# Hybrid trunk layer with S5, attention and gated MLP branches plus feed-forward

A Trainium2 kernel in Tile, and a series of changes to it. Each change is traced through the code, then its result is given.

The kernel walks a fixed plan of 536 weight units; each unit is loaded into a `raw` tile, split by ScalarE and VectorE into `hi` and `lo` parts, and multiplied by TensorE in three float32r products per tile pair. `manual_schedule` keeps PE, DVE, Activation and SP in code order, while Pool work is left to the scheduler. `run_T`, `run_N` and `run_last` accumulate in `ps_mm`; the first two queue evacuations in `late`, which `flush()` issues when their slot number comes due, and `run_last` evacuates at once. Between units, `pump()` advances generator tasks such as `norm1_sums`, `s5_run`, `attention` and `gmlp` under a DVE-time credit, and a `BAR` ends a task's turn for that unit. Most activations share the 32 slots of tag `a4`, and Tile adds all semaphores from the order of accesses in the code.

## The inputs

The reference program's inputs, by name, type and shape:

~~~text
x: float32 [1, 256, 2048]
norm1_g: float32 [1, 2048]
w_in: float32 [1, 2048, 12288]
b_gate: float32 [1, 3, 2048]
gm_norm_g: float32 [1, 1024]
gm_w_s: float32 [1, 8, 128, 128]
gm_b_s: float32 [1, 8, 128]
s5_lambda_re: float32 [1, 64, 64]
s5_lambda_im: float32 [1, 64, 64]
s5_log_dt: float32 [1, 64]
s5_b_re: float32 [1, 64, 64, 16]
s5_b_im: float32 [1, 64, 64, 16]
s5_c_re: float32 [1, 64, 16, 64]
s5_c_im: float32 [1, 64, 16, 64]
s5_d: float32 [1, 1024]
s5_w_glu: float32 [1, 1024, 1024]
s5_b_glu: float32 [1, 1024]
w_branch: float32 [1, 3, 1024, 2048]
w_out: float32 [1, 2048, 2048]
norm2_g: float32 [1, 2048]
w_mlp_in: float32 [1, 2048, 8192]
w_mlp_out: float32 [1, 8192, 2048]
final_g: float32 [2048]
~~~

## The kernel

This version passes the check below.

~~~python
import math
from contextlib import ExitStack
import numpy as np
import concourse.bass as bass
import concourse.tile as tile
from concourse import mybir
from concourse._compat import with_exitstack
F32 = mybir.dt.float32
F32R = mybir.dt.float32r
I32 = mybir.dt.int32
AF = mybir.ActivationFunctionType
ALU = mybir.AluOpType
AX = mybir.AxisListType
P = 128
D = 2048
T = 256
NT = T // P
KT = D // P
MIX = 1024
MT = MIX // P
FF = 8192
NPAIR = 32
EPS = 1e-6
NACT = 32
NRAW = 4
MANUAL = [getattr(mybir.EngineType, n) for n in ("PE", "DVE", "Activation", "SP")]
UNIT_NS = 2560.0
NCRED = 2
MAGIC = 12582912.0
C_G1, C_G2, C_BG, C_GM, C_D, C_GLU = 0, 16, 32, 80, 88, 96
NCOLS = 104
class Split:
    def __init__(self, ctx, nkt, name):
        self.ctx, self.name = ctx, name
        self.t = [None] * (nkt // 2)
    def pair(self, i):
        if self.t[i] is None:
            self.t[i] = self.ctx.a4([P, 2, 2, T], F32R, f"{self.name}{i}")
        return self.t[i]
    def hi(self, kt):
        return self.pair(kt // 2)[:, kt % 2, 0, :]
    def lo(self, kt):
        return self.pair(kt // 2)[:, kt % 2, 1, :]
class Ctx:
    pass
class Metered:
    def __init__(self, eng):
        self.eng, self.spent = eng, 0.0
    def __getattr__(self, name):
        fn = getattr(self.eng, name)
        def call(*a, **kw):
            o = kw.get("out", a[0] if a else None)
            n = 1
            for d in o.shape[1:]:
                n *= d
            if name == "tensor_reduce":
                n = 16
            fast = name in ("tensor_scalar", "memset", "tensor_copy")
            self.spent += (180 if n <= 128 else 65) + n * (0.52 if fast else 1.042)
            return fn(*a, **kw)
        return call
@with_exitstack
def hybrid_trunk(
    ctx: ExitStack,
    tc: tile.TileContext,
    x: bass.AP,
    w_in: bass.AP,
    w_br: bass.AP,
    w_out: bass.AP,
    w_glu: bass.AP,
    w_m1: bass.AP,
    w_m2: bass.AP,
    cols: bass.AP,
    final_g: bass.AP,
    gm_ws: bass.AP,
    gm_bs: bass.AP,
    s5_par: bass.AP,
    s5_b: bass.AP,
    s5_c: bass.AP,
    out: bass.AP,
):
    nc = tc.nc
    V, S, G, PE = Metered(nc.vector), nc.scalar, nc.gpsimd, nc.tensor
    ctx.enter_context(tc.manual_schedule(engines=set(MANUAL)))
    const = ctx.enter_context(tc.tile_pool(name="const", bufs=1))
    acts = ctx.enter_context(tc.tile_pool(name="acts", bufs=NACT))
    wraw = ctx.enter_context(tc.tile_pool(name="wraw", bufs=NRAW))
    whi = ctx.enter_context(tc.tile_pool(name="whi", bufs=4))
    wlo = ctx.enter_context(tc.tile_pool(name="wlo", bufs=4))
    s5w = ctx.enter_context(tc.tile_pool(name="s5w", bufs=2))
    dram = ctx.enter_context(tc.tile_pool(name="dram", bufs=1, space=bass.MemoryType.DRAM))
    ps_mm = ctx.enter_context(tc.tile_pool(name="ps_mm", bufs=4, space=bass.MemoryType.PSUM))
    ps_sd = ctx.enter_context(tc.tile_pool(name="ps_sd", bufs=4, space=bass.MemoryType.PSUM))
    env = Ctx()
    def a4(shape, dt, name):
        return acts.tile(shape, dt, tag="a4", name=name)
    env.a4 = a4
    def cst(shape, name, dt=F32):
        return const.tile(shape, dt, tag=name, name=name)
    def t2k(shape, name):
        return s5w.tile(shape, F32, tag="t2k", name=name)
    def side(name):
        return ps_sd.tile([P, 512], F32, tag="sd", name=name)
    units = []
    def add_units(src, g, k0, k1):
        r = []
        for ku in range(k0, k1):
            r.append(len(units))
            units.append(src[g, ku])
        return r
    plan = []
    for kind, i, g in (("s5", 0, 4), ("s5", 1, 5), ("q", 0, 6), ("k", 0, 8), ("v", 0, 10),
                       ("q", 1, 7), ("k", 1, 9), ("v", 1, 11),
                       ("vg", 0, 2), ("vg", 1, 3), ("u", 0, 0), ("u", 1, 1)):
        plan.append((kind, i, add_units(w_in, g, 0, 8)))
    for d in range(4):
        for n in (2, 0):
            plan.append((f"gate{n}", d, add_units(w_in, 12 + 4 * n + d, 0, 8)))
            plan.append((f"br{n}", d, add_units(w_br[n], d, 0, 4)))
    for d in range(4):
        plan.append(("gate1", d, add_units(w_in, 12 + 4 + d, 0, 8)))
    for i in range(2):
        plan.append(("glu", i, add_units(w_glu, i, 0, 4)))
    for d in range(4):
        plan.append(("br1", d, add_units(w_br[1], d, 0, 4)))
    for i in range(4):
        plan.append(("out", i, add_units(w_out, i, 0, 8)))
    for q in range(4):
        for i in range(4):
            plan.append(("m1", (q, i), add_units(w_m1, 4 * q + i, 0, 8)))
        for i in range(4):
            plan.append(("m2", (q, i), add_units(w_m2, i, 8 * q, 8 * q + 8)))
    raws, loaded = [], {}
    def dma_to(n):
        while len(raws) <= min(n, len(units) - 1):
            u = len(raws)
            raw = wraw.tile([P, 2, 512], F32, tag="raw", name=f"raw{u}")
            nc.sync.dma_start(raw, units[u])
            raws.append(raw)
    nconv = [0]
    def conv_to(n, parts=1):
        while nconv[0] <= min(n, len(units) - 1):
            u = nconv[0]
            dma_to(u)
            raw = raws[u]
            raws[u] = None
            if u >= len(units) - 4:
                hi, lo = (a4([P, 2, 512], F32R, f"{n_}{u}") for n_ in ("hi", "lo"))
            else:
                hi = whi.tile([P, 2, 512], F32R, tag="hi", name=f"hi{u}")
                lo = wlo.tile([P, 2, 512], F32R, tag="lo", name=f"lo{u}")
            w = 2 // parts
            for j in range(parts):
                k = slice(j * w, j * w + w)
                S.copy(hi[:, k, :], raw[:, k, :])
                V.tensor_sub(lo[:, k, :], raw[:, k, :], hi[:, k, :].bitcast(F32))
            loaded[u] = (hi, lo)
            nconv[0] += 1
    BAR = "bar"
    tasks = []
    credit = [0.0]
    def pump():
        credit[0] = min(credit[0] + UNIT_NS - V.spent, NCRED * UNIT_NS)
        V.spent = 0.0
        for ent in list(tasks):
            while credit[0] > V.spent:
                try:
                    c = next(ent[1])
                except StopIteration:
                    tasks.remove(ent)
                    break
                if c == BAR:
                    break
    def drain(name):
        for ent in list(tasks):
            if ent[0] == name:
                for _ in ent[1]:
                    pass
                tasks.remove(ent)
    def spawn(name, gen, front=True):
        tasks.insert(0 if front else len(tasks), (name, gen))
    slot = [0]
    late = []
    def flush():
        while late and late[0][0] <= slot[0]:
            late.pop(0)[1]()
    def begin_unit(u, lead):
        dma_to(u + 5)
        conv_to(u + lead)
        flush()
        return loaded.pop(u)
    def end_unit():
        pump()
        slot[0] += 1
    def run_T(us, src, evac, lead=3, mid=None, delay=1):
        ps = [ps_mm.tile([P, 2, T], F32, tag="mm", name=f"mm{us[0]}_{b}") for b in range(2)]
        nk = len(us)
        for i, u in enumerate(us):
            hi, lo = begin_unit(u, lead)
            for nb in range(4):
                po = ps[nb // 2][:, nb % 2, :]
                for k in range(2):
                    kt = 2 * i + k
                    wh = hi[:, k, nb * P:(nb + 1) * P]
                    PE.matmul(po, lhsT=wh, rhs=src.hi(kt), start=kt == 0 and nb % 2 == 0, stop=False)
                    PE.matmul(po, lhsT=wh, rhs=src.lo(kt), start=False, stop=False)
                if nb == 1 and mid is not None:
                    mid(i)
            for nb in range(4):
                po = ps[nb // 2][:, nb % 2, :]
                for k in range(2):
                    kt = 2 * i + k
                    PE.matmul(po, lhsT=lo[:, k, nb * P:(nb + 1) * P], rhs=src.hi(kt), start=False,
                              stop=kt == 2 * nk - 1 and nb % 2 == 1)
            if i == nk - 1:
                for b in range(2):
                    late.append((slot[0] + delay, lambda b=b: evac(b, ps[b])))
                flush()
            end_unit()
    def run_N(us, src, evac):
        ps = [ps_mm.tile([P, 512], F32, tag="mm", name=f"mm{us[0]}_{tt}") for tt in range(NT)]
        nk = len(us)
        for i, u in enumerate(us):
            hi, lo = begin_unit(u, 3)
            for part in range(2):
                for tt in range(NT):
                    for k in range(2):
                        kt = 2 * i + k
                        xh = src.hi(kt)[:, tt * P:(tt + 1) * P]
                        xl = src.lo(kt)[:, tt * P:(tt + 1) * P]
                        if part == 0:
                            PE.matmul(ps[tt], lhsT=xh, rhs=hi[:, k, :], start=kt == 0, stop=False)
                            PE.matmul(ps[tt], lhsT=xl, rhs=hi[:, k, :], start=False, stop=False)
                        else:
                            PE.matmul(ps[tt], lhsT=xh, rhs=lo[:, k, :], start=False,
                                      stop=kt == 2 * nk - 1)
            if i == nk - 1:
                for tt in range(NT):
                    late.append((slot[0] + 1, lambda tt=tt: evac(tt, ps[tt])))
            end_unit()
    def run_last(us, src, evac):
        w = []
        nk = len(us)
        for tt, c0, c1 in ((0, 0, 512), (1, 0, 256), (1, 256, 512)):
            ps = ps_mm.tile([P, 512], F32, tag="mm", name=f"mml{tt}_{c0}")
            po = ps[:, 0:c1 - c0]
            for kt in range(2 * nk):
                if kt % 2 == 0 and tt == 0:
                    w.append(begin_unit(us[kt // 2], 5))
                    slot[0] += 1
                hi, lo = (t[:, kt % 2, c0:c1] for t in w[kt // 2])
                xh = src.hi(kt)[:, tt * P:(tt + 1) * P]
                xl = src.lo(kt)[:, tt * P:(tt + 1) * P]
                PE.matmul(po, lhsT=xh, rhs=hi, start=kt == 0, stop=False)
                PE.matmul(po, lhsT=xh, rhs=lo, start=False, stop=False)
                PE.matmul(po, lhsT=xl, rhs=hi, start=False, stop=kt == 2 * nk - 1)
            evac(tt, c0, c1, po)
    def inv_rms(ss, n, name):
        w = ss.shape[1]
        s = cst([P, w], name + "_s")
        V.tensor_reduce(out=s, in_=ss, axis=AX.X, op=ALU.add)
        V.tensor_scalar(out=s, in0=s, scalar1=1.0 / n, scalar2=EPS, op0=ALU.mult, op1=ALU.add)
        r = cst([P, w], name + "_r")
        G.tensor_tensor(r, s, mhalf[:, 0:w], ALU.pow)
        return r
    def sumsq(src, acc, junk):
        S.activation(junk, src, AF.Square, accum_out=acc)
    def split1(dst, kt, src):
        S.copy(dst.hi(kt), src)
        V.tensor_sub(dst.lo(kt), src, dst.hi(kt).bitcast(F32))
    def split2(dst, i, src):
        t = dst.pair(i)
        S.copy(t[:, :, 0, :], src)
        V.tensor_sub(t[:, :, 1, :], src, t[:, :, 0, :].bitcast(F32))
    def transposes(chunk, half, name):
        pts = []
        for j in range(2):
            pt = side(f"{name}_{j}")
            for tt in range(NT):
                PE.transpose(pt[:, tt * P:(tt + 1) * P],
                             chunk[:, tt, (2 * half + j) * P:(2 * half + j + 1) * P], ident)
            pts.append(pt)
        return pts
    def split_scaled(pts, dst, kt0, gcol):
        for j, pt in enumerate(pts):
            kt = kt0 + j
            sc = colv[:, gcol + kt:gcol + kt + 1]
            S.activation(dst.hi(kt), pt[:, :T], AF.Copy, scale=sc)
            V.scalar_tensor_tensor(out=dst.lo(kt), in0=pt[:, :T], scalar=sc,
                                   in1=dst.hi(kt).bitcast(F32), op0=ALU.mult, op1=ALU.subtract)
    xt = [a4([P, NT, 512], F32, f"x{c}") for c in range(4)]
    def load_x(c, lo=0, hi=512):
        nc.sync.dma_start(xt[c][:, :, lo:hi],
                          x[:, c * 512 + lo:c * 512 + hi].rearrange("(a p) c -> p a c", p=P))
    load_x(0, 0, 256)
    dma_to(0)
    load_x(0, 256, 512)
    dma_to(1)
    load_x(1)
    dma_to(2)
    load_x(2)
    dma_to(3)
    load_x(3)
    mhalf = cst([P, NT], "mhalf")
    V.memset(mhalf, -0.5)
    S.copy(cst([P, NT], "warm"), mhalf)
    colv = cst([P, NCOLS], "colv")
    S.dma_start(colv, cols)
    par = cst([P, 3, NPAIR], "par")
    S.dma_start(par, s5_par)
    ones = cst([P, P], "ones")
    G.memset(ones, 1.0)
    ident = cst([P, P], "ident")
    G.affine_select(out=ident, in_=ones, pattern=[[1, P]], compare_op=ALU.is_equal,
                    fill=0.0, base=0, channel_multiplier=-1)
    nones = cst([P, P], "nones")
    G.memset(nones, -1.0)
    ntri = cst([P, P], "ntri")
    G.affine_select(out=ntri, in_=nones, pattern=[[-1, P]], compare_op=ALU.is_gt,
                    fill=0.0, base=0, channel_multiplier=1)
    xs = Split(env, KT, "xs")
    ss1 = cst([P, NT, 4], "ss1")
    ssv = cst([P, NT, 2], "ssv")
    ss2 = cst([P, NT, 4], "ss2")
    ss3 = cst([P, NT, 5], "ss3")
    V.memset(ss3, 0.0)
    rbc = cst([P, T], "rbc")
    r1 = []
    def x_half(i):
        c, half = divmod(i, 2)
        pt = transposes(xt[c], half, f"xt{i}")
        split_scaled(pt, xs, 2 * i, C_G1)
    def norm1_sums():
        for c in range(4):
            for tt in range(NT):
                sumsq(xt[c][:, tt, :], ss1[:, tt, c:c + 1], xt[c][:, tt, :])
            yield BAR
        yield from norm1_rows()
    def norm1_rows():
        r1.append(inv_rms(ss1, D, "r1"))
        yield BAR
        diag = [t2k([P, P], f"diag{tt}") for tt in range(NT)]
        for tt in range(NT):
            V.tensor_scalar(out=diag[tt], in0=ident, scalar1=r1[0][:, tt:tt + 1], scalar2=None, op0=ALU.mult)
        yield BAR
        pr = side("prow")
        for tt in range(NT):
            PE.matmul(pr[:, tt * P:(tt + 1) * P], lhsT=ones, rhs=diag[tt], start=True, stop=True)
        yield BAR
        S.copy(rbc, pr[:, :T])
    s5x = [a4([P, 4, T], F32, f"s5x{i}") for i in range(2)]
    gs = Split(env, MT, "gs")
    ud = dram.tile([P, MT, 2, T], F32R, name="ud")
    bd = dram.tile([P, MT, 2, 2 * P], F32R, name="bd")
    st = {}
    def s5_split_b():
        for i in range(2):
            br = a4([P, 4, 2 * P], F32, f"br{i}")
            S.dma_start(br, s5_b[:, 4 * i:4 * i + 4])
            yield BAR
            yield BAR
            hi = a4([P, 4, 2 * P], F32R, f"bh{i}")
            lo = a4([P, 4, 2 * P], F32R, f"bl{i}")
            S.copy(hi, br)
            V.tensor_sub(lo, br, hi.bitcast(F32))
            yield 1135
            yield BAR
            G.dma_start(bd[:, 4 * i:4 * i + 4, 0, :], hi)
            G.dma_start(bd[:, 4 * i:4 * i + 4, 1, :], lo)
    def s5_split_u(i):
        hi = a4([P, 4, T], F32R, f"uh{i}")
        lo = a4([P, 4, T], F32R, f"ul{i}")
        S.copy(hi, s5x[i])
        V.tensor_sub(lo, s5x[i], hi.bitcast(F32))
        yield 1135
        yield BAR
        G.dma_start(ud[:, 4 * i:4 * i + 4, 0, :], hi)
        G.dma_start(ud[:, 4 * i:4 * i + 4, 1, :], lo)
    def dve_exp(dst, src, name):
        sh = list(src.shape)
        def tmp(n, dt=F32):
            return s5w.tile(sh, dt, tag="e" + n, name=f"{name}_{n}", bufs=1)
        xc, n, r, p, n1 = tmp("x"), tmp("n"), tmp("r"), tmp("p"), tmp("m")
        V.tensor_scalar(out=xc, in0=src, scalar1=-104.0, scalar2=89.0, op0=ALU.max, op1=ALU.min)
        V.tensor_scalar(out=n, in0=xc, scalar1=1.4426950408889634, scalar2=MAGIC, op0=ALU.mult, op1=ALU.add)
        V.tensor_scalar(out=n, in0=n, scalar1=-MAGIC, scalar2=None, op0=ALU.add)
        V.scalar_tensor_tensor(out=r, in0=n, scalar=-0.693359375, in1=xc, op0=ALU.mult, op1=ALU.add)
        V.scalar_tensor_tensor(out=r, in0=n, scalar=2.12194440e-4, in1=r, op0=ALU.mult, op1=ALU.add)
        yield 500
        V.tensor_scalar(out=p, in0=r, scalar1=1.0 / 5040, scalar2=None, op0=ALU.mult)
        for f in (720, 120, 24, 6, 2, 1):
            V.scalar_tensor_tensor(out=p, in0=p, scalar=1.0 / f, in1=r, op0=ALU.add, op1=ALU.mult)
        V.tensor_scalar(out=p, in0=p, scalar1=1.0, scalar2=None, op0=ALU.add)
        yield 800
        V.tensor_scalar(out=n1, in0=n, scalar1=0.5, scalar2=MAGIC, op0=ALU.mult, op1=ALU.add)
        V.tensor_scalar(out=n1, in0=n1, scalar1=-MAGIC, scalar2=None, op0=ALU.add)
        V.tensor_sub(n, n, n1)
        for i, m in enumerate((n1, n)):
            e = tmp(f"i{i}", I32)
            V.tensor_scalar(out=e, in0=m, scalar1=8388608.0, scalar2=127.0 * 8388608.0,
                            op0=ALU.mult, op1=ALU.add)
            V.tensor_mul(p if i == 0 else dst, p, e.bitcast(F32))
        yield 700
    def s5_prep():
        lre, lim, ldt = par[:, 0, :], par[:, 1, :], par[:, 2, :]
        sh = [P, NPAIR]
        def tl(n):
            return cst(sh, "s5_" + n)
        dt, mag, a, b = tl("dt"), tl("mag"), tl("a"), tl("b")
        yield from dve_exp(dt, ldt, "edt")
        V.tensor_mul(a, lre, dt)
        yield from dve_exp(mag, a, "emag")
        V.tensor_mul(a, lim, dt)
        V.tensor_scalar(out=b, in0=a, scalar1=0.15915494309189535, scalar2=MAGIC, op0=ALU.mult, op1=ALU.add)
        V.tensor_scalar(out=b, in0=b, scalar1=-MAGIC, scalar2=None, op0=ALU.add)
        for c in (-6.28125, -0.0019350051879882812, -3.019916050561733e-07):
            V.scalar_tensor_tensor(out=a, in0=b, scalar=c, in1=a, op0=ALU.mult, op1=ALU.add)
        V.tensor_scalar(out=a, in0=a, scalar1=-3.1415925, scalar2=3.1415925, op0=ALU.max, op1=ALU.min)
        cs = cst([P, 2, NPAIR], "s5_cs")
        sh_ = tl("shalf")
        yield 700
        yield BAR
        S.activation(cs[:, 1, :], a, AF.Sin)
        S.activation(sh_, a, AF.Sin, scale=0.5)
        yield BAR
        V.tensor_mul(sh_, sh_, sh_)
        V.tensor_scalar(out=cs[:, 0, :], in0=sh_, scalar1=-2.0, scalar2=1.0, op0=ALU.mult, op1=ALU.add)
        nre, nim, den = tl("nre"), tl("nim"), tl("den")
        V.tensor_mul(nre, mag, cs[:, 0, :])
        V.tensor_scalar(out=nre, in0=nre, scalar1=-1.0, scalar2=None, op0=ALU.add)
        V.tensor_mul(nim, mag, cs[:, 1, :])
        V.tensor_mul(den, lre, lre)
        V.tensor_mul(a, lim, lim)
        V.tensor_add(den, den, a)
        V.reciprocal(den, den)
        yield 1000
        kre, kim = tl("kre"), tl("kim")
        V.tensor_mul(kre, nre, lre)
        V.tensor_mul(a, nim, lim)
        V.tensor_add(kre, kre, a)
        V.tensor_mul(kre, kre, den)
        V.tensor_mul(kim, nim, lre)
        V.tensor_mul(a, nre, lim)
        V.tensor_sub(kim, kim, a)
        V.tensor_mul(kim, kim, den)
        yield 800
        e1 = a4([P, 2, NPAIR, 16], F32, "e1")
        e16 = a4([P, 2, NPAIR, 8], F32, "e16")
        t1 = s5w.tile([P, 2, NPAIR, 8], F32, tag="T1", name="et1", bufs=1)
        t2 = s5w.tile([P, 2, NPAIR, 8], F32, tag="T2", name="et2", bufs=1)
        def unit_len():
            V.tensor_mul(t1[:, :, :, 0], cs, cs)
            V.tensor_add(a, t1[:, 0, :, 0], t1[:, 1, :, 0])
            V.tensor_scalar(out=a, in0=a, scalar1=-0.5, scalar2=1.5, op0=ALU.mult, op1=ALU.add)
            V.tensor_mul(cs, cs, a[:, None, :].to_broadcast([P, 2, NPAIR]))
        unit_len()
        for e, ms in ((e1, (1, 2, 4, 8)), (e16, (1, 2, 4))):
            V.memset(e[:, 0, :, 0:1], 1.0)
            V.memset(e[:, 1, :, 0:1], 0.0)
            for m in ms:
                bc = [P, 2, NPAIR, m]
                v1, v2, e0 = t1[:, :, :, 0:m], t2[:, :, :, 0:m], e[:, :, :, 0:m]
                V.tensor_mul(v1, e0, cs[:, 0:1, :, None].to_broadcast(bc))
                V.tensor_mul(v2, e0, cs[:, 1:2, :, None].to_broadcast(bc))
                V.tensor_sub(e[:, 0, :, m:2 * m], v1[:, 0], v2[:, 1])
                V.tensor_add(e[:, 1, :, m:2 * m], v1[:, 1], v2[:, 0])
                yield 300 + 100 * m
                b2 = [P, 2, NPAIR]
                u1, u2 = t1[:, :, :, 0], t2[:, :, :, 0]
                V.tensor_mul(u1, cs, cs[:, 0:1, :].to_broadcast(b2))
                V.tensor_mul(u2, cs, cs[:, 1:2, :].to_broadcast(b2))
                V.tensor_sub(cs[:, 0, :], u1[:, 0], u2[:, 1])
                V.tensor_add(cs[:, 1, :], u1[:, 1], u2[:, 0])
                unit_len()
                yield 900
        st.update(mag=mag, kre=kre, kim=kim, e1=e1, e16=e16, e128=cs)
    def s5_run():
        mag, kre, kim, e1, e16, e128 = (st[n] for n in ("mag", "kre", "kim", "e1", "e16", "e128"))
        bu_of, cks, cts, st_of, bs_of, tab, py, pbs, tmp = {}, {}, {}, {}, {}, {}, {}, {}, {}
        bdv = bd.rearrange("(i p) h s c -> p h s i c", p=32)
        udv = ud.rearrange("(i p) h s c -> p h s i c", p=32)
        def stack(ch):
            h, c = divmod(ch, 2)
            bs = s5w.tile([P, 2, 2 * P], F32R, tag="bs", name=f"bs{ch}")
            su = s5w.tile([P, 2, T], F32R, tag="su", name=f"su{ch}")
            for blk in range(3):
                rows = slice(32 * blk, 32 * blk + 32)
                G.dma_start(bs[rows], bdv[:, h, blk % 2, 2 * c:2 * c + 2])
                G.dma_start(su[rows], udv[:, h, blk // 2, 2 * c:2 * c + 2])
            bs_of[ch], st_of[ch] = bs, su
            if c == 1:
                ct = s5w.tile([P, 2, 4, 32], F32, tag="ct", name=f"ct{h}", bufs=1)
                S.dma_start(ct, s5_c[:, h])
                cts[h] = ct
        def bu_mm(ch):
            su, bs = st_of.pop(ch), bs_of.pop(ch)
            pbs[ch] = []
            for j in range(2):
                pb = side(f"pb{ch}_{j}")
                for ri in range(2):
                    PE.matmul(pb[:, ri * T:(ri + 1) * T], lhsT=bs[0:96, j, ri * P:(ri + 1) * P],
                              rhs=su[0:96, j, :], start=True, stop=True)
                pbs[ch].append(pb)
        def bu_evac(ch):
            bu = a4([P, 2, 2, T], F32, f"bu{ch}")
            for j, pb in enumerate(pbs.pop(ch)):
                S.copy(bu[:, :, j, :], pb.rearrange("p (r t) -> p r t", r=2))
            bu_of[ch] = bu
        def make_ck(h):
            ct = cts.pop(h)
            ck = s5w.tile([P, 2, 4, 32], F32, tag="ck", name=f"ck{h}")
            u1 = s5w.tile([P, 2, 4, 32], F32, tag="T1", name=f"cu1_{h}", bufs=1)
            u2 = s5w.tile([P, 2, 4, 32], F32, tag="T2", name=f"cu2_{h}", bufs=1)
            js = slice(4 * h, 4 * h + 4)
            bc = [P, 2, 4, 32]
            V.tensor_mul(u1, ct, kre[:, None, js, None].to_broadcast(bc))
            V.tensor_mul(u2, ct, kim[:, None, js, None].to_broadcast(bc))
            V.tensor_sub(ck[:, 0], u1[:, 0], u2[:, 1])
            f = "p j c -> p (j c)"
            V.scalar_tensor_tensor(out=ck[:, 1].rearrange(f), in0=u1[:, 1].rearrange(f), scalar=-1.0,
                                   in1=u2[:, 0].rearrange(f), op0=ALU.mult, op1=ALU.subtract)
            cks[h] = ck
        def table_a(ch):
            j0 = 2 * ch
            cs = tab[ch] = a4([P, 2, 2, T], F32, f"cs{ch}")
            t1 = s5w.tile([P, 2, 2, P], F32, tag="T1", name=f"tt1_{ch}", bufs=1)
            t2 = s5w.tile([P, 2, 2, P], F32, tag="T2", name=f"tt2_{ch}", bufs=1)
            bc = [P, 2, 8, 16]
            def hi_(ri):
                return e16[:, ri, j0:j0 + 2, :, None].to_broadcast(bc)
            def lo_(ri):
                return e1[:, ri, j0:j0 + 2, None, :].to_broadcast(bc)
            def v4(t, ri):
                return t[:, ri].rearrange("p j (a b) -> p j a b", a=8)
            for ri in range(2):
                V.tensor_mul(v4(t1, ri), hi_(0), lo_(ri))
                V.tensor_mul(v4(t2, ri), hi_(1), lo_(ri))
                yield 670
            V.tensor_sub(cs[:, 0, :, 0:P], t1[:, 0], t2[:, 1])
            V.tensor_add(cs[:, 1, :, 0:P], t1[:, 1], t2[:, 0])
            yield 670
        def table_b(ch):
            cs = tab[ch]
            m = tmp[ch] = t2k([P, 2, 2, P], f"td{ch}")
            for j in range(2):
                jj = 2 * ch + j
                for ri in range(2):
                    S.activation(m[:, ri, j, :], cs[:, 1, j, 0:P], AF.Copy, scale=e128[:, 1 - ri, jj:jj + 1])
        def table_c(ch):
            cs, m = tab[ch], tmp.pop(ch)
            for j in range(2):
                jj = 2 * ch + j
                for ri in range(2):
                    V.scalar_tensor_tensor(out=cs[:, ri, j, P:T], in0=cs[:, 0, j, 0:P],
                                           scalar=e128[:, ri, jj:jj + 1], in1=m[:, ri, j, :],
                                           op0=ALU.mult, op1=ALU.add if ri else ALU.subtract)
                yield 400
        def rotate(cs, z, sign):
            t1 = s5w.tile([P, 2, 2, T], F32, tag="T1", name="rt1", bufs=1)
            t2 = s5w.tile([P, 2, 2, T], F32, tag="T2", name="rt2", bufs=1)
            f1 = "p r j t -> p r (j t)"
            bc = [P, 2, 2 * T]
            csf = cs.rearrange(f1)
            zf = z.rearrange(f1)
            V.tensor_mul(t1.rearrange(f1), zf, csf[:, 0:1, :].to_broadcast(bc))
            yield 1135
            V.tensor_mul(t2.rearrange(f1), zf, csf[:, 1:2, :].to_broadcast(bc))
            yield 1135
            if sign > 0:
                V.tensor_sub(z[:, 0], t1[:, 0], t2[:, 1])
                yield 600
                V.tensor_add(z[:, 1], t1[:, 1], t2[:, 0])
                yield 600
            else:
                V.tensor_add(z[:, 0], t1[:, 0], t2[:, 1])
                yield 600
                V.tensor_sub(z[:, 1], t1[:, 1], t2[:, 0])
                yield 600
        def y_mm(h):
            py[h] = side(f"py{h}")
            s = [bu_of.pop(2 * h + c) for c in range(2)]
            for ri in range(2):
                for i in range(4):
                    PE.matmul(py[h][32 * i:32 * i + 32, :T], lhsT=cks[h][:, ri, i, :],
                              rhs=s[i // 2][:, ri, i % 2, :], start=ri == 0, stop=ri == 1,
                              tile_position=(0, 32 * i))
        def y_evac(h):
            y = s5x[h // 4][:, h % 4, :]
            V.scalar_tensor_tensor(out=y, in0=y, scalar=colv[:, C_D + h:C_D + h + 1],
                                   in1=py.pop(h)[:, :T], op0=ALU.mult, op1=ALU.add)
            S.activation(y, y, AF.Gelu_apprx_tanh)
            yield 0
        stack(0)
        yield from table_a(0)
        yield BAR
        stack(1)
        table_b(0)
        yield BAR
        bu_mm(0)
        yield from table_c(0)
        yield BAR
        bu_evac(0)
        for ch in range(16):
            yield BAR
            if ch + 2 < 16:
                stack(ch + 2)
            if ch + 1 < 16:
                bu_mm(ch + 1)
            if ch > 0 and ch % 2 == 0:
                y_mm(ch // 2 - 1)
            yield BAR
            if ch + 1 < 16:
                bu_evac(ch + 1)
            if ch > 0 and ch % 2 == 0:
                yield from y_evac(ch // 2 - 1)
            yield from rotate(tab[ch], bu_of[ch], -1)
            if ch + 1 < 16:
                yield from table_a(ch + 1)
            for j in range(2):
                jj = 2 * ch + j
                for ri in range(2):
                    z = bu_of[ch][:, ri, j, :]
                    V.tensor_tensor_scan(out=z, data0=mag[:, jj:jj + 1].to_broadcast([P, T]), data1=z,
                                         initial=0.0, op0=ALU.mult, op1=ALU.add)
                yield 700
            if ch + 1 < 16:
                table_b(ch + 1)
            yield from rotate(tab.pop(ch), bu_of[ch], 1)
            if ch % 2 == 0:
                make_ck(ch // 2)
                yield 1200
            if ch + 1 < 16:
                yield from table_c(ch + 1)
        yield BAR
        yield BAR
        y_mm(7)
        yield BAR
        yield from y_evac(7)
        yield BAR
        for i in range(4):
            split2(gs, i, s5x[i // 2][:, 2 * (i % 2):2 * (i % 2) + 2, :])
            yield 0
    qT, kT, vN = [None, None], [None, None], [None, None]
    yc = Split(env, MT, "yc")
    def attention(half):
        scale = 1.0 / math.sqrt(P)
        fl = "p e b t -> p (e b t)"
        for hb in (2 * half, 2 * half + 1):
            hs = (2 * hb, 2 * hb + 1)
            pz = []
            for h in hs:
                q, k = qT[h // 4][:, h % 4, :], kT[h // 4][:, h % 4, :]
                p = side(f"pz{h}")
                PE.matmul(p[:, 0:T], lhsT=k[:, 0:P], rhs=q, start=True, stop=True)
                PE.matmul(p[:, T:T + P], lhsT=k[:, P:T], rhs=q[:, P:T], start=True, stop=True)
                pz.append(p)
            yield BAR
            za = a4([P, 2, 3, P], F32, f"za{hb}")
            le = a4([P, 2, 3, P], F32, f"le{hb}")
            for e in range(2):
                S.activation(za[:, e].rearrange("p b t -> p (b t)"), pz[e][:, 0:T + P], AF.Copy, scale=scale)
                G.affine_select(out=za[:, e, 0:3:2, :], in_=za[:, e, 0:3:2, :], pattern=[[0, 2], [1, P]],
                                compare_op=ALU.is_gt, fill=-1e30, base=0, channel_multiplier=-1)
            yield BAR
            sp = a4([P, 2, 3, P], F32, f"sp{hb}")
            zf, lf, sf = za.rearrange(fl), le.rearrange(fl), sp.rearrange(fl)
            S.activation(lf, zf, AF.Abs)
            S.activation(lf, lf, AF.Exp, scale=-1.0)
            S.activation(lf, lf, AF.Ln, bias=1.0)
            yield BAR
            yield BAR
            V.scalar_tensor_tensor(out=sf, in0=zf, scalar=0.0, in1=lf, op0=ALU.max, op1=ALU.add)
            V.scalar_tensor_tensor(out=zf, in0=zf, scalar=0.0, in1=lf, op0=ALU.min, op1=ALU.subtract)
            yield 1700
            yield BAR
            pcs = []
            for e, h in enumerate(hs):
                pc = side(f"pc{h}")
                PE.matmul(pc[:, 0:T], lhsT=ntri, rhs=sp[:, e, 0:2, :].rearrange("p b t -> p (b t)"),
                          start=True, stop=False)
                PE.matmul(pc[:, P:T], lhsT=nones, rhs=sp[:, e, 2, :], start=False, stop=True)
                PE.matmul(pc[:, T:T + P], lhsT=ntri, rhs=sp[:, e, 2, :], start=True, stop=True)
                pcs.append(pc)
            yield BAR
            for e in range(2):
                V.tensor_add(le[:, e].rearrange("p b t -> p (b t)"), pcs[e][:, 0:T + P],
                             za[:, e].rearrange("p b t -> p (b t)"))
            S.activation(lf, lf, AF.Exp)
            yield 1000
            yield BAR
            v = vN[hb // 2]
            pys = []
            for e, h in enumerate(hs):
                p = side(f"pyc{h}")
                c0 = (h % 4) * P
                PE.matmul(p[:, 0:T], lhsT=v[:, 0, c0:c0 + P],
                          rhs=le[:, e, 0:2, :].rearrange("p b t -> p (b t)"), start=True, stop=False)
                PE.matmul(p[:, P:T], lhsT=v[:, 1, c0:c0 + P], rhs=le[:, e, 2, :], start=False, stop=True)
                pys.append(p)
            yield BAR
            for e, h in enumerate(hs):
                split1(yc, h, pys[e][:, 0:T])
            yield 700
    uT, vg = [None, None], [None, None]
    ya = Split(env, MT, "ya")
    gm = {}
    def gmlp_load():
        ws = a4([P, MT, P], F32, "ws")
        S.dma_start(ws, gm_ws)
        bs = a4([P, MT, P], F32, "bs")
        S.dma_start(bs, gm_bs.partition_broadcast(P))
        gm.update(ws=ws, bs=bs)
    def gmlp():
        ws, bs = gm["ws"], gm["bs"]
        G.affine_select(out=ws, in_=ws, pattern=[[0, MT], [1, P]], compare_op=ALU.is_ge, fill=0.0,
                        base=0, channel_multiplier=-1)
        rv = inv_rms(ssv, MIX, "rv")
        yield 200
        yield BAR
        for g in range(2):
            for tt in range(NT):
                V.tensor_scalar(out=vg[g][:, tt, :], in0=vg[g][:, tt, :], scalar1=rv[:, tt:tt + 1],
                                scalar2=None, op0=ALU.mult)
            yield 700
        yield BAR
        while "u" not in gm:
            yield BAR
        for i in range(MT // 2):
            pm = side(f"pm{i}")
            pv = pm.rearrange("p (g c t) -> p g c t", g=2, c=NT)
            for e in range(2):
                g = 2 * i + e
                c0 = (g % 4) * P
                for c in range(NT):
                    PE.matmul(pv[:, e, c, :], lhsT=vg[g // 4][:, c, c0:c0 + P], rhs=ws[:, g, :],
                              start=True, stop=True)
            yield BAR
            m = t2k([P, 2, T], f"gmix{i}")
            for e in range(2):
                g = 2 * i + e
                V.scalar_tensor_tensor(out=m[:, e, :].rearrange("p (c t) -> p c t", c=NT), in0=pv[:, e],
                                       scalar=colv[:, C_GM + g:C_GM + g + 1],
                                       in1=bs[:, g:g + 1, :].to_broadcast([P, NT, P]),
                                       op0=ALU.mult, op1=ALU.add)
            g = 2 * i
            V.tensor_mul(m, m, uT[g // 4][:, g % 4:g % 4 + 2, :])
            yield 1300
            split2(ya, i, m)
            yield 600
    merged, gate, x2, st2, ffs, fg = {}, {}, [], {}, {}, []
    yb = Split(env, MT, "yb")
    ms = Split(env, KT, "ms")
    xs2 = Split(env, KT, "xz")
    def finish(tt):
        r = inv_rms(ss3[:, tt:tt + 1, :], D, f"r3_{tt}")
        for c in range(4):
            v = x2[c][:, tt, :]
            if c % 2 == 0:
                V.tensor_scalar(out=v, in0=v, scalar1=r, scalar2=None, op0=ALU.mult)
            else:
                S.activation(v, v, AF.Copy, scale=r)
            (nc.sync if c % 2 == 0 else nc.scalar).dma_start(
                out[tt * P:(tt + 1) * P, c * 512:(c + 1) * 512], v)
    b2t = [P, 2, T]
    rb = rbc[:, None, :].to_broadcast(b2t)
    def do_proj(kind, i, us):
        dsts = {"s5": s5x, "q": qT, "k": kT, "u": uT}[kind]
        def ev(b, ps):
            if dsts[i] is None:
                dsts[i] = a4([P, 4, T], F32, f"{kind}{i}")
            dst = dsts[i]
            o = dst[:, 2 * b:2 * b + 2, :]
            V.tensor_mul(o, ps, rb)
            if kind == "u":
                S.activation(o, o, AF.Gelu_apprx_tanh)
                if i == 1 and b == 1:
                    gm["u"] = True
            if kind == "s5" and b == 1:
                spawn(f"su{i}", s5_split_u(i))
                if i == 1:
                    spawn("s5", s5_go(), front=False)
        run_T(us, xs, ev)
    def s5_go():
        while any(n in ("s5p", "s5b", "su0", "su1") for n, _ in tasks):
            yield BAR
        for _ in range(3):
            yield BAR
        yield from s5_run()
    def do_nat(kind, i, us):
        dsts = vN if kind == "v" else vg
        def ev(tt, ps):
            if tt == 0:
                dsts[i] = a4([P, NT, 512], F32, f"{kind}{i}")
            dst = dsts[i]
            S.activation(dst[:, tt, :], ps, AF.Gelu_apprx_tanh if kind == "vg" else AF.Copy,
                         scale=r1[0][:, tt:tt + 1])
            if kind == "vg":
                sumsq(dst[:, tt, :], ssv[:, tt, i:i + 1], ps)
            if kind == "v" and tt == 1:
                spawn(f"att{i}", attention(i))
            if kind == "vg" and i == 1 and tt == 1:
                spawn("gmlp", gmlp())
        if kind == "vg" and i == 1:
            gmlp_load()
        run_N(us, xs, ev)
    def do_gate(n, d, us):
        def ev(b, ps):
            if b == 0:
                gate[n, d] = a4([P, 4, T], F32, f"gate{n}_{d}")
            gt = gate[n, d]
            V.tensor_mul(gt[:, 2 * b:2 * b + 2, :], ps, rb)
            for nb in (2 * b, 2 * b + 1):
                c = C_BG + 16 * n + 4 * d + nb
                S.activation(gt[:, nb, :], gt[:, nb, :], AF.Sigmoid, bias=colv[:, c:c + 1])
        run_T(us, xs, ev)
    def do_branch(n, d, us):
        if n != 1:
            drain({2: "att1", 0: "gmlp"}[n])
        def ev(b, ps):
            gt = gate[n, d]
            if n == 2:
                merged[d] = gt
            g = gt[:, 2 * b:2 * b + 2, :]
            m = merged[d][:, 2 * b:2 * b + 2, :]
            V.tensor_mul(g, g, ps)
            if n != 2:
                V.tensor_add(m, m, g)
            if n == 1:
                split2(ms, 2 * d + b, m)
        run_T(us, {2: yc, 0: ya, 1: yb}[n], ev)
    def do_glu(i, us):
        if i == 0:
            drain("s5")
        def ev(b, ps):
            t = t2k([P, 2, T], f"glu{i}_{b}")
            for e in range(2):
                c = C_GLU + 4 * i + 2 * b + e
                S.activation(t[:, e, :], ps[:, e, :], AF.Sigmoid, bias=colv[:, c:c + 1])
            V.tensor_mul(t, t, s5x[i][:, 2 * b:2 * b + 2, :])
            split2(yb, 2 * i + b, t)
        run_T(us, gs, ev, delay=0)
    def do_out(c, us):
        t = a4([P, NT, 512], F32, f"x2_{c}")
        S.dma_start(t, x[:, c * 512:(c + 1) * 512].rearrange("(a p) c -> p a c", p=P))
        x2.append(t)
        def ev(tt, ps):
            V.tensor_add(t[:, tt, :], t[:, tt, :], ps)
            sumsq(t[:, tt, :], ss2[:, tt, c:c + 1], ps)
            if tt == 1:
                spawn(f"tr{c}", tr())
                if c == 3:
                    spawn("r2", rr(), front=False)
        def tr():
            for half in range(2):
                yield BAR
                pts = transposes(t, half, f"zt{c}_{half}")
                yield BAR
                split_scaled(pts, xs2, 4 * c + 2 * half, C_G2)
                yield 800
        def rr():
            r2 = inv_rms(ss2, D, "r2")
            rsq = st2["rsq"] = cst([P, NT], "rsq")
            yield BAR
            V.tensor_mul(rsq, r2, r2)
        run_N(us, ms, ev)
    def do_m1(q, i, us):
        if i == 0:
            ffs[q] = Split(env, 16, f"ff{q}_")
        def ev(b, ps):
            t = t2k([P, 2, T], f"relu{q}_{i}_{b}")
            S.activation(t, ps, AF.Relu)
            V.tensor_mul(t, t, t)
            split2(ffs[q], 2 * i + b, t)
        run_T(us, xs2, ev)
    def do_m2(q, c, us):
        if q == 3 and c == 0:
            for j in range(2):
                f = a4([P, 2, 512], F32, f"fg{j}")
                S.dma_start(f, final_g[j * 1024:(j + 1) * 1024].rearrange("(a c) -> a c", a=2)
                            .partition_broadcast(P))
                fg.extend((f[:, 0, :], f[:, 1, :]))
        def ev_at(tt, c0, c1, ps):
            v = x2[c][:, tt, c0:c1]
            V.scalar_tensor_tensor(out=v, in0=ps, scalar=st2["rsq"][:, tt:tt + 1], in1=v,
                                   op0=ALU.mult, op1=ALU.add)
            if q == 3:
                part = c + (c0 > 0)
                sumsq(v, ss3[:, tt, part:part + 1], ps)
                V.tensor_mul(v, v, fg[c][:, c0:c1])
                if c == 3 and c1 == 512:
                    finish(tt)
        if (q, c) == (3, 3):
            run_last(us, ffs[q], ev_at)
        else:
            run_N(us, ffs[q], lambda tt, ps: ev_at(tt, 0, 512, ps))
    for kind, arg, us in plan:
        if kind == "s5" and arg == 0:
            x_half(0)
            conv_to(0, parts=2)
            def ev0(b, ps):
                V.tensor_mul(s5x[0][:, 2 * b:2 * b + 2, :], ps, rb)
                if b == 1:
                    spawn("su0", s5_split_u(0))
            def mid0(i):
                if i == 0:
                    x_half(1)
                elif i in (1, 3, 5):
                    x_half(i + 1)
                    conv_to(i + 1)
                    x_half(i + 2)
                conv_to(max(i + 1, {4: 6, 5: 7, 6: 8, 7: 10}.get(i, 0)))
                if i == 6:
                    spawn("rows", norm1_sums())
                if i == 7:
                    spawn("s5p", s5_prep(), front=False)
                    spawn("s5b", s5_split_b(), front=False)
            run_T(us, xs, ev0, lead=0, mid=mid0, delay=8)
        elif kind in ("s5", "q", "k", "u"):
            do_proj(kind, arg, us)
        elif kind in ("v", "vg"):
            do_nat(kind, arg, us)
        elif kind.startswith("gate"):
            do_gate(int(kind[4]), arg, us)
        elif kind.startswith("br"):
            do_branch(int(kind[2]), arg, us)
        elif kind == "glu":
            do_glu(arg, us)
        elif kind == "out":
            do_out(arg, us)
        elif kind == "m1":
            do_m1(*arg, us)
        else:
            do_m2(*arg, us)
def _tiles(w):
    k, n = w.shape
    return np.ascontiguousarray(w.reshape(k // 256, 2, P, n // 512, 512).transpose(3, 0, 2, 1, 4))
def _cols(v):
    return v.reshape(-1, P).T
def _layout(x, norm1_g, w_in, b_gate, gm_norm_g, gm_w_s, gm_b_s, s5_lambda_re, s5_lambda_im, s5_log_dt,
            s5_b_re, s5_b_im, s5_c_re, s5_c_im, s5_d, s5_w_glu, s5_b_glu, w_branch, w_out, norm2_g,
            w_mlp_in, w_mlp_out, final_g):
    a = {}
    a["x"] = x.reshape(T, D)
    a["w_in"] = _tiles(w_in[0])
    a["w_br"] = np.stack([_tiles(w_branch[0, n]) for n in range(3)])
    a["w_out"] = _tiles(w_out[0])
    a["w_glu"] = _tiles(s5_w_glu[0])
    a["w_m1"] = _tiles(w_mlp_in[0])
    a["w_m2"] = _tiles(w_mlp_out[0])
    a["cols"] = np.concatenate([_cols(norm1_g[0]), _cols(norm2_g[0]), _cols(b_gate[0]), _cols(gm_norm_g[0]),
                                _cols(s5_d[0]), _cols(s5_b_glu[0])], axis=1)
    a["final_g"] = final_g
    a["gm_ws"] = gm_w_s[0].transpose(2, 0, 1)
    a["gm_bs"] = gm_b_s[0]
    def states(v):
        return v.reshape(NPAIR, P).T
    par = np.empty((P, 3, NPAIR), np.float32)
    par[:, 0] = states(s5_lambda_re[0])
    par[:, 1] = states(s5_lambda_im[0])
    par[:, 2] = states(np.broadcast_to(s5_log_dt[0][:, None], (64, 64)))
    a["s5_par"] = par
    b = np.zeros((4, 2, 16, 8, 2, 2, 64), np.float32)
    c = np.zeros((2, 64, 8, 2, 4, 2, 16), np.float32)
    for ri, (bb, cc) in enumerate(((s5_b_re, s5_c_re), (s5_b_im, s5_c_im))):
        bb = bb[0].reshape(8, 4, 2, 64, 16)
        cc = cc[0].reshape(8, 4, 2, 16, 64)
        for r in range(2):
            b[:, r, :, :, ri, r, :] = bb[:, :, r].transpose(1, 3, 0, 2)
            c[r, :, :, ri, :, r, :] = cc[:, :, r].transpose(3, 0, 1, 2)
    a["s5_b"] = b.reshape(P, 8, 2 * P)
    a["s5_c"] = c.reshape(P, 8, 2, 4, 32)
    return {n: np.ascontiguousarray(v) for n, v in a.items()}
def kernel(**inputs):
    import concourse.bacc as _bacc
    from concourse.bass_utils import run_bass_kernel_spmd as _run
    nc = _bacc.Bacc("TRN2", target_bir_lowering=False, num_devices=1)
    arrays = {f"in_{n}": v for n, v in _layout(**{n: np.asarray(v) for n, v in inputs.items()}).items()}
    args = {n[3:]: nc.dram_tensor(n, v.shape, mybir.dt.from_np(v.dtype), kind="ExternalInput").ap()
            for n, v in arrays.items()}
    args["out"] = nc.dram_tensor("out_0", (T, D), F32, kind="ExternalOutput").ap()
    with tile.TileContext(nc) as tc:
        hybrid_trunk(tc, **args)
    r = _run(nc, [arrays], core_ids=[0])
    return r.results[0]["out_0"].reshape(1, T, D)
~~~

## The check

Each version is built for the chip and then run in the instruction-level simulator with its race detector on. The run must end, and the outputs must be finite and agree with the reference within bounds. A version can fail by a data race (a PSUM bank conflict among them), a semaphore race, a deadlock, NaN or inf, wrong values, a read of memory that it has not written, or a refusal by the build. The simulator fills memory that was never written with NaN and refuses most reads of bytes that still belong to an earlier tile. Tile gives a tile its slot at its first write; tiles of one tag take their slots in the order in which the code first writes them, while other ready work may be reordered; a deadlock over slots is found when the kernel is built.

## Change 1, to the kernel above

~~~diff
--- before.py
+++ after.py
@@ -342,7 +342,7 @@
         diag = [t2k([P, P], f"diag{tt}") for tt in range(NT)]
         for tt in range(NT):
             V.tensor_scalar(out=diag[tt], in0=ident, scalar1=r1[0][:, tt:tt + 1], scalar2=None, op0=ALU.mult)
-        yield BAR
+        yield 600
         pr = side("prow")
         for tt in range(NT):
             PE.matmul(pr[:, tt * P:(tt + 1) * P], lhsT=ones, rhs=diag[tt], start=True, stop=True)
@@ -576,20 +576,29 @@
                 yield 600
                 V.tensor_sub(z[:, 1], t1[:, 1], t2[:, 0])
                 yield 600
-        def y_mm(h):
-            py[h] = side(f"py{h}")
-            s = [bu_of.pop(2 * h + c) for c in range(2)]
-            for ri in range(2):
-                for i in range(4):
+        def y_mm(ch):
+            h, c = divmod(ch, 2)
+            if c == 0:
+                py[h] = side(f"py{h}")
+            s = bu_of.pop(ch)
+            for j in range(2):
+                i = 2 * c + j
+                for ri in range(2):
                     PE.matmul(py[h][32 * i:32 * i + 32, :T], lhsT=cks[h][:, ri, i, :],
-                              rhs=s[i // 2][:, ri, i % 2, :], start=ri == 0, stop=ri == 1,
+                              rhs=s[:, ri, j, :], start=ri == 0, stop=ri == 1,
                               tile_position=(0, 32 * i))
-        def y_evac(h):
+        def y_evac(ch):
+            h, c = divmod(ch, 2)
+            if c == 0:
+                return
             y = s5x[h // 4][:, h % 4, :]
             V.scalar_tensor_tensor(out=y, in0=y, scalar=colv[:, C_D + h:C_D + h + 1],
                                    in1=py.pop(h)[:, :T], op0=ALU.mult, op1=ALU.add)
+            yield 335
             S.activation(y, y, AF.Gelu_apprx_tanh)
-            yield 0
+            yield BAR
+            split1(gs, h, y)
+            yield 335
         stack(0)
         yield from table_a(0)
         yield BAR
~~~

The change rewrites `y_mm` and `y_evac` to take a chunk index, splits each head into `gs` inside `y_evac`, and replaces a BAR in `norm1_rows`. Two things are to be checked: whether the calls in `s5_run` cover every chunk of `bu_of` and every head of `s5x`, and whether each `ck` tile gets a slot without waiting on matmuls queued behind its write.

The loop still calls `y_mm(ch // 2 - 1)` at even `ch` from 2 to 14, then `y_mm(7)`. As chunk indices, 0 to 7 take `bu` 0 to 7 and heads 0 to 3. `y_mm` never reads `bu` 8 to 15, and heads 4 to 7 of `s5x` get no output. That fault gives wrong values, but slots are settled in the build, before any value exists.

`ck` has two slots, and `make_ck(h)` writes at `ch = 2h`. For `h` up to 2, `cks[h]` is now read at `ch = 4h + 2` and `4h + 4`. `ck0` ends at 4, so `ck2` takes its slot. At 6, `ck3` finds `ck1`, last read at 8, and `ck2`, last read at 12, so its first write blocks DVE.

Before `y_mm(3)` lie three `BAR`s and 11,500 ns of chunk-7 DVE work, against a 5,120 ns credit cap: at least four units. Conversion leads by three, so one unit's `lo` sits behind `ck3` on DVE. The Trainium skill's PSUM page says MATMULs start and complete in program order. `y_mm(3)` waits for `lo`, `lo` for `ck3`, `ck3` for `y_mm(3)`.

Verdict: it deadlocks.

Result: the version deadlocked.

~~~text
DeadlockException: Deadlock detected!
Tile ck3_4671 (needed by I-4676, InstTensorTensor from kernel.py::60) is waiting for a slot of tag 'ck' of pool 's5w' (bufs=2); all of that tag's slots are held by ck1_2878, ck2_3906.
Tile raw134_4767 (needed by I-4768, InstDMACopy from kernel.py::138) is waiting for a slot of tag 'raw' of pool 'wraw' (bufs=4); all of that tag's slots are held by raw130_4609, raw131_4641, raw132_4678, raw133_4714.
Tile bs11_5549 (needed by I-5551, InstDMACopy from kernel.py::488) is waiting for a slot of tag 'bs' of pool 's5w' (bufs=2); all of that tag's slots are held by bs10_5108, bs9_4751.
Tile su11_5550 (needed by I-5552, InstDMACopy from kernel.py::489) is waiting for a slot of tag 'su' of pool 's5w' (bufs=2); all of that tag's slots are held by su10_5109, su9_4752.
[cut]
~~~

## Change 2, to the kernel above

~~~diff
--- before.py
+++ after.py
@@ -109,10 +109,10 @@
             units.append(src[g, ku])
         return r
     plan = []
-    for kind, i, g in (("s5", 0, 4), ("s5", 1, 5), ("q", 0, 6), ("k", 0, 8), ("v", 0, 10),
-                       ("q", 1, 7), ("k", 1, 9), ("v", 1, 11),
-                       ("vg", 0, 2), ("vg", 1, 3), ("u", 0, 0), ("u", 1, 1)):
-        plan.append((kind, i, add_units(w_in, g, 0, 8)))
+    for kind, grps in (("s5", (4, 5)), ("q", (6, 7)), ("k", (8, 9)), ("v", (10, 11)),
+                       ("vg", (2, 3)), ("u", (0, 1))):
+        for i, g in enumerate(grps):
+            plan.append((kind, i, add_units(w_in, g, 0, 8)))
     for d in range(4):
         for n in (2, 0):
             plan.append((f"gate{n}", d, add_units(w_in, 12 + 4 * n + d, 0, 8)))
@@ -160,7 +160,7 @@
     tasks = []
     credit = [0.0]
     def pump():
-        credit[0] = min(credit[0] + UNIT_NS - V.spent, NCRED * UNIT_NS)
+        credit[0] = min(credit[0] + UNIT_NS - V.spent, 2 * UNIT_NS)
         V.spent = 0.0
         for ent in list(tasks):
             while credit[0] > V.spent:
@@ -201,17 +201,13 @@
                 po = ps[nb // 2][:, nb % 2, :]
                 for k in range(2):
                     kt = 2 * i + k
-                    wh = hi[:, k, nb * P:(nb + 1) * P]
+                    wh, wl = (t[:, k, nb * P:(nb + 1) * P] for t in (hi, lo))
                     PE.matmul(po, lhsT=wh, rhs=src.hi(kt), start=kt == 0 and nb % 2 == 0, stop=False)
                     PE.matmul(po, lhsT=wh, rhs=src.lo(kt), start=False, stop=False)
+                    PE.matmul(po, lhsT=wl, rhs=src.hi(kt), start=False,
+                              stop=kt == 2 * nk - 1 and nb % 2 == 1)
                 if nb == 1 and mid is not None:
                     mid(i)
-            for nb in range(4):
-                po = ps[nb // 2][:, nb % 2, :]
-                for k in range(2):
-                    kt = 2 * i + k
-                    PE.matmul(po, lhsT=lo[:, k, nb * P:(nb + 1) * P], rhs=src.hi(kt), start=False,
-                              stop=kt == 2 * nk - 1 and nb % 2 == 1)
             if i == nk - 1:
                 for b in range(2):
                     late.append((slot[0] + delay, lambda b=b: evac(b, ps[b])))
~~~

The change groups the input projections by kind, writes the credit cap as a literal, and issues `run_T`'s `lo` matmuls beside the `hi` ones. Two things are to be checked: whether both `attention` tasks have written all of `yc` before branch 2 reads it, and whether every `a4` tile's first write gets a slot without waiting on work queued behind it.

`attention(1)`, heads 4 to 7, is emptied by `drain({2: "att1", 0: "gmlp"}[n])` ahead of unit 104, the first of branch 2. `attention(0)` is spawned at unit 56 and has 16 `BAR`s and six numeric yields, so 23 turns at most. Units 56 to 95 give 40 pumps. S5 stands behind it in `tasks`. DVE steps of `attention(1)`, `gmlp` and the first `u` evacuation, with its own two 1,730 ns steps, cost at most 15 turns. All of `yc` is issued before branch 2.

In code order `xs` 8, `s5x` 2, `e1` and `e16` 2, `cs` 2 and `bu` 3 make 17. An attention half holds at most 6 in its first block and 5 in its second, where `q` and `k` are finished. `vg0`, `ws` and `bs` arrive at unit 72: 17 + 12 + 3 = 32. `attention(0)` is in its second block by unit 80, where `vg1` arrives: 17 + 5 + 6 + 4 = 32. `attention(1)` is by unit 88, with `u0`: 17 + 5 + 5 + 5 = 32. Unit 96 gives 30, and the first `ya` pair after it 31. No first write needs a slot whose last access is issued later. In `run_T` the first matmul into each bank is still the one with `start=True`, and the last the one with `stop=True`.

Verdict: it passes the check.

Result: the version passed the check.

## Change 3, to the kernel above

~~~diff
--- before.py
+++ after.py
@@ -215,25 +215,20 @@
             if i == nk - 1:
                 for b in range(2):
                     late.append((slot[0] + delay, lambda b=b: evac(b, ps[b])))
-                flush()
             end_unit()
     def run_N(us, src, evac):
         ps = [ps_mm.tile([P, 512], F32, tag="mm", name=f"mm{us[0]}_{tt}") for tt in range(NT)]
         nk = len(us)
         for i, u in enumerate(us):
             hi, lo = begin_unit(u, 3)
-            for part in range(2):
-                for tt in range(NT):
-                    for k in range(2):
-                        kt = 2 * i + k
-                        xh = src.hi(kt)[:, tt * P:(tt + 1) * P]
-                        xl = src.lo(kt)[:, tt * P:(tt + 1) * P]
-                        if part == 0:
-                            PE.matmul(ps[tt], lhsT=xh, rhs=hi[:, k, :], start=kt == 0, stop=False)
-                            PE.matmul(ps[tt], lhsT=xl, rhs=hi[:, k, :], start=False, stop=False)
-                        else:
-                            PE.matmul(ps[tt], lhsT=xh, rhs=lo[:, k, :], start=False,
-                                      stop=kt == 2 * nk - 1)
+            for tt in range(NT):
+                for k in range(2):
+                    kt = 2 * i + k
+                    xh = src.hi(kt)[:, tt * P:(tt + 1) * P]
+                    xl = src.lo(kt)[:, tt * P:(tt + 1) * P]
+                    PE.matmul(ps[tt], lhsT=xh, rhs=hi[:, k, :], start=kt == 0, stop=False)
+                    PE.matmul(ps[tt], lhsT=xh, rhs=lo[:, k, :], start=False, stop=False)
+                    PE.matmul(ps[tt], lhsT=xl, rhs=hi[:, k, :], start=False, stop=kt == 2 * nk - 1)
             if i == nk - 1:
                 for tt in range(NT):
                     late.append((slot[0] + 1, lambda tt=tt: evac(tt, ps[tt])))
@@ -246,7 +241,7 @@
             po = ps[:, 0:c1 - c0]
             for kt in range(2 * nk):
                 if kt % 2 == 0 and tt == 0:
-                    w.append(begin_unit(us[kt // 2], 5))
+                    w.append(begin_unit(us[kt // 2], 3))
                     slot[0] += 1
                 hi, lo = (t[:, kt % 2, c0:c1] for t in w[kt // 2])
                 xh = src.hi(kt)[:, tt * P:(tt + 1) * P]
~~~

The change removes the `flush()` at the end of `run_T`, merges `run_N`'s two matmul passes into one, and lowers the conversion lead in `run_last` from 5 to 3. Two things are to be checked: whether the `glu` evacuations write `yb` before branch 1's matmuls read it, and whether the `hi` and `lo` tiles held in `w` keep their slots through `run_last`'s final pass.

`do_glu` passes `delay=0`, so its entries in `late` carry the slot of its fourth unit. The next `begin_unit` runs one slot later, and its `flush()` tests `late[0][0] <= slot[0]`, so the entries are issued there. For `glu` 0 that is the first unit of `glu` 1; for `glu` 1 it is the first unit of `br1`, and `run_T` calls `begin_unit` before its first `PE.matmul`. All four `split2(yb, 2 * i + b, t)` calls stand ahead of every matmul that reads `yb`, and Tile makes those reads wait.

The plan has 536 units, and `run_last` takes 528 to 535. From 532 on, `u >= len(units) - 4` puts `hi` and `lo` in `a4`. Units 528 to 531 fill the four slots of `whi` and of `wlo`: with lead 3, unit 531 is converted in the first `begin_unit`, into the slots of unit 527, whose matmuls `run_N` issued earlier. No later unit writes those tags. In `a4`, `x2` 4, `ffs[3]` 8, `fg` 2 and these 8 make 22 of 32. Every tile in `w` keeps its slot through the third pass.

Verdict: it passes the check.

Result: the version passed the check.
